# A change to a kernel

A Trainium2 kernel in raw Bass. Each change is traced through the code before it is run; then its result is given, and at the end why.

## The inputs

From the reference program:

~~~python
D_MODEL = 1024
BATCH = 1
SEQ = 512
DEPTH = 4
N_MIXERS = 3
N_A_LAYERS = (DEPTH + 2) // 3
N_B_LAYERS = (DEPTH + 1) // 3
N_C_LAYERS = DEPTH // 3
NORM_EPS = 1e-6
NEG_BIG = -1e30
LB_FLOOR = 1e-30
A_WIDTH = D_MODEL
A_HEAD_DIM = 128
A_HEADS = A_WIDTH // A_HEAD_DIM
A_CHUNK = 64
B_HEAD_DIM = 64
B_HEADS = D_MODEL // B_HEAD_DIM
B_WIDTH = B_HEADS * B_HEAD_DIM
DILATED_GROUPS = ((128, 1), (512, 4), (2048, 16))
B_N_GROUPS = len(DILATED_GROUPS)
ALIBI_MAX_EXP = 8.0
C_WIDTH = D_MODEL
C_CHUNK = 128
C_GROUPS = 8
C_GROUP_DIM = C_WIDTH // C_GROUPS
kernel_name = 'hybrid_hgrn2_dilated_gmlp'
_drawn_inputs = setup_inputs
def setup_inputs(seed: int = 0) -> dict:
    key = jax.random.key(seed)
    ks = jax.random.split(key, 16)
    nrm = jax.random.normal
    f32 = jnp.float32
    return {
        'x': nrm(ks[0], (BATCH, SEQ, D_MODEL), f32),
        'norm_w': 1.0 + 0.02 * nrm(ks[1], (DEPTH, D_MODEL), f32),
        'a_w_in': nrm(ks[2], (N_A_LAYERS, D_MODEL, 4 * A_WIDTH), f32) * D_MODEL ** -0.5,
        'a_lower_bounds': 0.1 * nrm(ks[3], (N_A_LAYERS, A_WIDTH), f32),
        'a_o_norm_w': 1.0 + 0.02 * nrm(ks[4], (N_A_LAYERS, A_HEAD_DIM), f32),
        'a_w_out': nrm(ks[5], (N_A_LAYERS, A_WIDTH, D_MODEL), f32) * A_WIDTH ** -0.5,
        'b_w_in': nrm(ks[6], (N_B_LAYERS, D_MODEL, (3 * B_N_GROUPS + 1) * B_WIDTH), f32) * D_MODEL ** -0.5,
        'b_q_norm_w': 1.0 + 0.02 * nrm(ks[7], (N_B_LAYERS, B_N_GROUPS, B_HEAD_DIM), f32),
        'b_k_norm_w': 1.0 + 0.02 * nrm(ks[8], (N_B_LAYERS, B_N_GROUPS, B_HEAD_DIM), f32),
        'b_w_out': nrm(ks[9], (N_B_LAYERS, B_WIDTH, D_MODEL), f32) * B_WIDTH ** -0.5,
        'c_w_in': nrm(ks[10], (N_C_LAYERS, D_MODEL, 3 * C_WIDTH), f32) * D_MODEL ** -0.5,
        'c_v_norm_w': 1.0 + 0.02 * nrm(ks[11], (N_C_LAYERS, C_WIDTH), f32),
        'c_v_norm_b': 0.02 * nrm(ks[12], (N_C_LAYERS, C_WIDTH), f32),
        'c_w_s': nrm(ks[13], (N_C_LAYERS, C_GROUPS, C_CHUNK, C_CHUNK), f32) * C_CHUNK ** -0.5,
        'c_b_s': 1.0 + 0.1 * nrm(ks[14], (N_C_LAYERS, C_GROUPS, C_CHUNK), f32),
        'c_w_out': nrm(ks[15], (N_C_LAYERS, C_WIDTH, D_MODEL), f32) * C_WIDTH ** -0.5,
    }
def setup_inputs(seed=0):
    import zlib
    import numpy as np
    out = dict(_drawn_inputs(seed))
    spreads = {}
    factors = {'a_lower_bounds': 8.0,
     'a_o_norm_w': 3.845,
     'b_q_norm_w': 8.0,
     'b_k_norm_w': 8.0,
     'c_v_norm_w': 8.0,
     'c_v_norm_b': 8.0}
    for name, (base, spread) in spreads.items():
        noise = np.random.default_rng([zlib.crc32(name.encode()), seed]).standard_normal(out[name].shape)
        drawn = base * np.exp(spread * noise) if base else spread * noise
        out[name] = __import__('jax').numpy.asarray(drawn.astype(out[name].dtype))
    for name, factor in factors.items():
        out[name] = (out[name] * factor).astype(out[name].dtype)
    return out
~~~

## The kernel

This version passes the check below. Parts that the changes do not touch are left out, as marked.

~~~python
from contextlib import ExitStack
import numpy as np
import concourse.bass as bass
from concourse import mybir
F32 = mybir.dt.float32
F32R = mybir.dt.float32r
U8 = mybir.dt.uint8
ALU = mybir.AluOpType
ACT = mybir.ActivationFunctionType
AX = mybir.AxisListType.X
P = 128
D = 1024
S = 512
KT = D // P
TT = S // P
HEADS = D // P
# ... lines 17 to 22 left out
B_PARTS = (0, 1, 3, 4, 5, 6, 7, 8, 2, 9)
A_CHUNKS, B_CHUNKS, OUT_CHUNKS = len(A_PARTS), len(B_PARTS), 8
# ... lines 25 to 30 left out
C_V_CHUNKS, C_UG_CHUNKS = 8, 16
# ... lines 32 to 37 left out
B_UNITS = 12
B_BANKS = B_UNITS + 2
B_TURNS = 7
QK_TURNS = (0, 1, 3, 5, 7, 9, 11)
B_SLOTS = 4
SLOT_AT = (8, 28, 44, 60, 76, 92)
# ... lines 44 to 46 left out
ACC_OF = (HEADS * A_CHUNKS, HEADS * B_BANKS, 4 * TT + C_UG_CHUNKS, HEADS * A_CHUNKS)
# ... lines 48 to 62 left out
    last = C_V_CHUNKS + C_UG_CHUNKS - 2
    return pair_ring(c) if c < last else (2, 5)[c - last]
def shape_constants():
    ident = np.eye(P, dtype=np.float32)
# ... lines 67 to 76 left out
        at = P * TT + n * 64 * TT
        masks[:, at:at + 64 * TT] = np.tile(own.astype(np.uint8), (1, TT))
    i, j = np.arange(P)[:, None], np.arange(P)[None, :]
    before = np.where(j >= i, j - i - P, MASKED)
# ... lines 81 to 89 left out
def build(nc, x, norm_w, a_w_in, a_lower_bounds, a_o_norm_w, a_w_out, b_w_in, b_q_norm_w, b_k_norm_w,
# ... lines 91 to 95 left out
    def sem(name):
        return ctx.enter_context(nc.semaphore(name))
    with ctx:
# ... lines 99 to 107 left out
        ident = sb("ident", [P, P])
# ... lines 109 to 115 left out
        def carve(start, *shape):
            n = int(np.prod(shape))
            assert start + n <= 17008
            v = scratch[:, start:start + n]
            if len(shape) == 2:
                v = v.rearrange("p (a b) -> p a b", a=shape[0])
            if len(shape) == 3:
                v = v.rearrange("p (a b c) -> p a b c", a=shape[0], b=shape[1])
            return v, start + n
        at = 0
        a_q, at = carve(at, 2, S)
        a_k, at = carve(at, 2, S)
        a_t, at = carve(at, 2, 2 * S)
        a_v, at = carve(at, 2, S)
        a_gate, at = carve(at, 2, S)
        a_sig, at = carve(at, 3, S)
        a_vt, at = carve(at, TT, P)
        a_sd, at = carve(at, TT, P)
        a_kt, at = carve(at, 3, P)
        a_st, at = carve(at, 3, P)
        a_sq, at = carve(at, TT, P)
        a_on, at = carve(at, TT, P)
        a_ss, at = carve(at, 3, TT)
        a_qk, at = carve(at, S + S // 2)
# ... lines 140 to 142 left out
        at = 0
        b_raw, at = carve(at, B_UNITS, 256)
        b_qk, at = carve(at, 6, S)
        b_v, at = carve(at, 2, 2 * TT, P)
        b_v0, at = carve(at, TT, P)
        b_vf, at = carve(at, S)
        b_g, at = carve(at, 2, S)
        b_sg, at = carve(at, S)
# ... lines 151 to 157 stand in the diff
        b_d = b_lse[:, 0]
        b_ss, at = carve(at, B_UNITS * 4)
        b_rs, at = carve(at, B_UNITS * 4)
        b_m, at = carve(at, 4 * B_SLOTS)
        b_l, at = carve(at, 4 * B_SLOTS)
        b_rl, at = carve(at, 4 * B_SLOTS)
        b_lnl, at = carve(at, 4 * B_SLOTS)
        slope = sb("slope", [P, 48])
        at = 0
        c_v, at = carve(at, TT, D)
        c_base, at = carve(at, HEADS, P)
        c_ones, at = carve(at, P)
        c_ws, at = carve(at, HEADS, P)
        c_wt, at = carve(at, HEADS, P)
        c_bs, at = carve(at, HEADS, P)
        c_sp, at = carve(at, S)
        c_x2, at = carve(at, 2, S)
        c_z, at = carve(at, 2, S)
        c_u, at = carve(at, 2, S)
        c_g, at = carve(at, 2, S)
        c_st, at = carve(at, TT, 12)
        c_mv, at = carve(at, TT, 4)
        causal, at = carve(at, P)
        ps = [ctx.enter_context(nc.psum_tensor(f"ps{n}", [P, S], F32)) for n in range(8)]
        acc = ps[0:2]
        score = ps[2:4]
        turn = ps[4:6]
# ... lines 185 to 190 left out
        s_x = [sem(f"s_x{t}") for t in range(TT)]
        s_normw = sem("s_normw")
# ... lines 193 to 198 stand in the diff
        vec_step = sem("vec_step")
        rstd_done = sem("rstd_done")
# ... lines 201 to 214 left out
        acc_ready = sem("acc_ready")
# ... lines 216 to 252 left out
        s_biased = sem("s_biased")
        m_done = sem("m_done")
        e_done = sem("e_done")
        pT_ready = sem("pT_ready")
# ... lines 257 to 259 left out
        vf_done = sem("vf_done")
# ... lines 261 to 275 left out
        bgate_done = sem("bgate_done")
# ... lines 277 to 306 left out
        def static(v):
            return isinstance(v, int)
        def iterations(eng, body, peeled=0):
            body(0, 0, True, False, False)
            body(0, 1, True, True, False)
            with eng.Fori(1, HEADS // 2 - peeled) as j:
                body(j, 0, True, True, True)
                body(j, 1, True, True, True)
            for j in range(HEADS // 2 - peeled, HEADS // 2):
                body(j, 0, True, True, True)
                body(j, 1, True, True, True)
            body(HEADS // 2, 0, False, True, True)
            body(HEADS // 2, 1, False, False, True)
        def terms(a, b):
            return ((a[0], b[0]), (a[1], b[0]), (a[0], b[1]))
        def h_part(buf, n, t, half):
            ks = slice(half * 4, half * 4 + 4)
# ... lines 324 to 337 left out
        def keys_from(u):
            return P if u == 0 else 0
# ... lines 340 to 350 left out
        def _(sp):
# ... lines 352 to 362 left out
            def load_layer(n, w, parts):
                per = len(parts)
                def body(j, par, proj, mix, end):
# ... lines 366 to 380 left out
            for n in range(layers):
# ... lines 382 to 391 left out
                if n == 2:
# ... lines 393 to 395 left out
                    sp.dma_start(c_bs, c_b_s[0:1].to_broadcast([P, HEADS, P])).then_inc(s_cvec, 16)
# ... lines 397 to 405 left out
        def _(pool):
            pool.dma_start(ident[:], c_ident).then_inc(s_ident, 16)
# ... lines 408 to 418 left out
        def _(pe):
# ... lines 420 to 449 left out
            def wide(n, k, tiles):
                pe.wait_ge(y_lo, KT * n + k + 1)
                if k == 0:
                    pe.wait_ge(lo_done, OUT0[n] + 4)
                for t in tiles:
                    last = token_step(wide_bank(n, t)[:], None, k, t)
                    if k == KT - 1:
                        last.then_inc(out_ready, 1)
# ... lines 458 to 468 left out
            def lead_in(n):
# ... lines 470 to 484 left out
                if n == 0:
                    pe.wait_ge(h_lo, 6)
                    pe.wait_ge(s_const, 16 * SMALL_CONSTANTS)
                    nc.tensor.transpose(spare[:, 0:40], vec_rows[:], ident[0:40, 0:40]).then_inc(s_vecT, 1)
                if n != 2:
                    pe.wait_ge(h_lo, 8 * n + 8)
            def v_unit(n, p, t):
# ... lines 492 to 502 left out
                last.then_inc(acc_ready, 1)
            def layer_a(n, idx):
                H0 = HEADS * idx
                def body(j, par, proj, mix, end):
# ... lines 507 to 509 left out
                    later = not static(h) or h > H0
# ... lines 511 to 518 left out
                    def scores(g):
# ... lines 520 to 530 left out
                        if g < 2:
                            cols, to = (slice(0, S), bank[:]) if g == 0 else (slice(S, S + 256), bank[:, 0:256])
# ... lines 533 to 557 left out
                    def values():
                        pe.wait_ge(sd_done, h * 8 + 8)
                        pe.wait_ge(st_step, h * 3 + 3)
                        if later:
                            pe.wait_ge(on_done, h)
                        for t in range(TT):
                            to = obank[:, t * P:(t + 1) * P]
                            last = nc.tensor.matmul(to, a_sd[:, t], a_vt[:, t], start=True, stop=(t == 0))
                            if t:
                                last = nc.tensor.matmul(to, a_q[:, prev, t * P:(t + 1) * P], a_st[:, t - 1],
                                                        start=False, stop=True)
                        last.then_inc(o_ready, 1)
# ... lines 570 to 586 left out
                    steps = {}
# ... lines 588 to 604 left out
                    for ks in range(len(A_PARTS) * KT):
                        c, k = divmod(ks, KT)
                        if proj and static(i) and i == 0 and c < 2:
                            last = feature_step(acc[c][:, 256:S], a_ring(par, c), k, slice(256, S))
                            if k == KT - 1:
                                last.then_inc(acc_ready, 1)
                        elif proj:
# ... lines 612 to 615 left out
                            if k == KT - 1:
                                last.then_inc(acc_ready, 1)
                        for step in steps.get(ks, ()):
                            step()
                iterations(pe, body)
            def layer_b(n):
                def body(j, par, proj, mix, end):
                    i = j * 2 + par
# ... lines 624 to 630 stand in the diff
                        else:
                            pe.wait_ge(vf_done, h + 1)
                        if b >= 2:
                            pe.wait_ge(qkT_done, h * B_TURNS + (b - 1))
                        elif later:
                            pe.wait_ge((w_copied, w_diff)[b], h)
                        for t in range(TT):
                            of = b_raw[:, g * 4 + t, part * P:(part + 1) * P] if b < 6 else b_vf[:, t * P:(t + 1) * P]
                            last = nc.tensor.transpose(turn[b % 2][:, t * P:(t + 1) * P], of, ident[:])
                        last.then_inc(qkT_ready, 1)
                    def scores(w):
# ... lines 642 to 644 left out
                        if w or later:
                            pe.wait_ge(s_biased, h * B_SLOTS + w)
                        for k in range(2):
# ... lines 648 to 650 left out
                            for g in (1, 2) if stream else (0,):
                                for e in range(2):
                                    head = slice(e * 64, e * 64 + 64)
                                    if stream:
                                        to, keys = slice((g - 1) * P, g * P), tile
                                    else:
                                        to, keys = slice(keys_from(u), 2 * P), slice(max(t - 1, 0) * P, (t + 1) * P)
                                    last = nc.tensor.matmul(slot_half(score[e], k)[:, to], b_qk[head, 2 * g, tile],
# ... lines 659 to 661 left out
                    def turn_p(w):
                        pe.wait_ge(p_done, h * B_SLOTS + (w + 1))
                        for e in range(2):
                            if w == 0:
                                pe.wait_ge(qkT_done, h * B_TURNS + B_TURNS)
                            else:
# ... lines 668 to 674 stand in the diff
                        pe.wait_ge(pT_act, h * B_SLOTS + (w + 1))
                        pe.wait_ge(pT_dve, h * B_SLOTS + (w + 1))
                        if w % 2 == 0 and later:
# ... lines 678 to 680 left out
                        for at in range(keys_from(w), 4 * P, P):
# ... lines 682 to 690 left out
                    def turn_lse():
                        pe.wait_ge(lse_done, h + 1)
                        pe.wait_ge(pT_act, h * B_SLOTS + B_SLOTS)
                        pe.wait_ge(pT_dve, h * B_SLOTS + B_SLOTS)
                        for stream in range(2):
                            for t in range(TT):
                                tile = slice(t * P, (t + 1) * P)
                                last = nc.tensor.transpose(turn[stream][:, tile], b_lse[:, stream, tile], ident[:])
                            last.then_inc(lseT_ready, 1)
                    def bank_free(v):
                        if v >= 2:
                            pe.wait_ge(u_act, i * 12 + (v - 1))
# ... lines 703 to 728 stand in the diff
                            bank = acc[v % 2]
                            if k == 0:
# ... lines 731 to 736 left out
                            else:
                                g, t = divmod(v, TT)
                                half = b_half(par, g) * HALF
                                parts = 3 if g else 2
# ... lines 741 to 749 stand in the diff
                    pe.wait_ge(h_lo, 8 * n + 8)
                    for g in range(HEADS):
                        last = nc.tensor.transpose(turn[g // 4][:, g % 4 * P:(g % 4 + 1) * P], c_ws[:, g], ident[:])
                    last.then_inc(cwT_ready, 1)
                def weight_sums():
                    pe.wait_ge(cwT_done, 1)
                    pe.wait_ge(c_ones_done, 1)
                    for half in range(2):
                        last = nc.tensor.matmul(turn[half][:], c_ones, c_wt[:, half * 4:half * 4 + 4],
# ... lines 759 to 769 left out
                for p in range(LAYER_IN[n] // 2):
# ... lines 771 to 779 left out
                    for c in range(2):
# ... lines 781 to 789 left out
                        last.then_inc(acc_ready, 1)
# ... lines 791 to 810 left out
        def _(act):
# ... lines 812 to 821 left out
            def split_out(n, chunks):
                for c in chunks:
                    at = OUT0[n] + c
                    split_hi(at % RAW, 16 * (at // RAW + 1), OUT_RING[c], None)
# ... lines 826 to 829 left out
            def square(n, t):
# ... lines 831 to 839 left out
                nc.scalar.activation(stat[:, 4 + t:5 + t], stat[:, t:t + 1], ACT.Sqrt, scale=1.0 / D,
                                     bias=eps[:]).then_inc(root_done, 1)
# ... lines 842 to 873 left out
            def split_y(n, k):
                act.wait_ge(y_done, KT * n + k + 1)
                nc.scalar.activation(op_hi[:, k], y[:, k], ACT.Copy).then_inc(y_hi, 1)
# ... lines 877 to 881 left out
            def layer_a(n, idx):
                H0, A0, per = HEADS * idx, ACC0[n], len(A_PARTS)
                def body(j, par, proj, mix, end):
                    i = j * 2 + par
                    h = i + (H0 - 1)
                    later = not static(h) or h > H0
                    if mix:
                        act.wait_ge(acc_ready, i * 4 + A0)
# ... lines 890 to 903 left out
                    if proj:
# ... lines 905 to 907 left out
                        else:
                            act.wait_ge(acc_ready, i * 4 + A0)
                        split_chunks(IN0[n], per, j, par, (2, 3), a_ring)
                        act.wait_ge(acc_ready, i * 4 + (A0 + 1))
# ... lines 912 to 917 left out
                        act.wait_ge(acc_ready, i * 4 + (A0 + 2))
# ... lines 919 to 933 left out
                    if proj:
                        act.wait_ge(acc_ready, i * 4 + (A0 + 3))
# ... lines 936 to 938 left out
                    if mix:
# ... lines 940 to 945 left out
                        if not static(h) or h > 0:
                            act.wait_ge(rs_done, h)
                        nc.scalar.activation(a_ss[:, 1], a_ss[:, 0], ACT.Sqrt, scale=1.0 / P,
                                             bias=eps[:]).then_inc(oroot_done, 1)
                iterations(act, body)
            def layer_b(n):
                B0, per = ACC0[n], len(B_PARTS)
                def body(j, par, proj, mix, end):
                    i = j * 2 + par
# ... lines 955 to 961 stand in the diff
                        g, part = divmod(b, 2)
                        col = 18 + 3 * part + g
                        of, to = turn[b % 2][:], b_qk[:, b]
                        if g == 0:
                            of, to = by_residue(turn[b % 2]), by_token(to)
                        nc.scalar.activation(to, of, ACT.Copy, scale=vec[:, col:col + 1]).then_inc(qkT_done, 1)
                    def v_out():
                        act.wait_ge(qkT_ready, h * B_TURNS + B_TURNS)
                        if later:
# ... lines 971 to 984 stand in the diff
                        act.wait_ge(pT_ready, h * 8 + (2 * w + 1))
                        if w or later:
                            act.wait_ge(bo_ready, h * B_SLOTS + w)
                        first = keys_from(w)
                        nc.scalar.activation(b_pt[:, 0, first:], turn[0][:, first:], ACT.Copy).then_inc(pT_act, 1)
                    def log_sums():
                        act.wait_ge(e_done, h * 16 + 16)
                        if later:
                            act.wait_ge(lse_done, h)
                        nc.scalar.activation(b_lnl, b_l, ACT.Ln).then_inc(lnl_done, 1)
                    def weight_copy():
                        act.wait_ge(lseT_ready, h * 2 + 1)
                        if later:
                            act.wait_ge(mg_mul, h)
                        nc.scalar.activation(b_w, turn[0][:], ACT.Copy).then_inc(w_copied, 1)
                    def weight():
                        act.wait_ge(w_diff, h + 1)
                        nc.scalar.activation(b_w, b_w, ACT.Sigmoid, scale=-1.0).then_inc(w_sig, 1)
                    def dilated_out():
                        act.wait_ge(bo_ready, h * B_SLOTS + B_SLOTS)
                        if later:
                            act.wait_ge(mg_add, h)
                        nc.scalar.activation(by_token(b_t), by_residue(spare), ACT.Copy).then_inc(t_copied, 1)
                    def gate_sigmoid():
                        act.wait_ge(bgate_done, h + 1)
                        if later:
                            act.wait_ge(y_done, h + KT * n)
                        nc.scalar.activation(b_sg, b_g[:, prev], ACT.Sigmoid).then_inc(sg_done, 1)
                    def unit(u):
                        bank = acc[u % 2]
                        act.wait_ge(acc_ready, i * B_BANKS + (B0 + u + 1))
# ... lines 1016 to 1018 left out
                        if u == TT and not (static(i) and i < 2):
                            act.wait_ge(bo_ready, i * B_SLOTS - B_SLOTS)
# ... lines 1021 to 1023 left out
                    def group0_v():
                        act.wait_ge(acc_ready, i * B_BANKS + (B0 + B_UNITS + 1))
                        if mix:
                            act.wait_ge(qkT_ready, h * B_TURNS + B_TURNS)
                        nc.scalar.activation(by_token(b_vf), by_residue(acc[0]), ACT.Copy).then_inc(vf_done, 1)
                    def gate():
                        act.wait_ge(acc_ready, i * B_BANKS + (B0 + B_UNITS + 2))
                        if not (static(i) and i < 2):
                            act.wait_ge(bg_done, i - 1)
                        nc.scalar.activation(by_token(b_g[:, par]), by_residue(acc[1]), ACT.Copy).then_inc(bgate_done, 1)
                    def roots():
                        act.wait_ge(u_dve, i * 12 + 12)
                        if not (static(i) and i == 0):
                            act.wait_ge(qn_done, i * 3)
                        nc.scalar.activation(b_rs, b_ss, ACT.Sqrt, scale=1.0 / 64, bias=eps[:]).then_inc(broot_done, 1)
                    def chunks(cs, free):
# ... lines 1040 to 1045 stand in the diff
                            split_out(n, (c,))
                        else:
                            split_chunks(IN0[n], per, j if par == 0 else j + 1, 1 - par, (c,), b_ring)
                    plan = []
                    if proj:
                        first = static(i) and i == 0
# ... lines 1052 to 1058 stand in the diff
                        plan.append((41, lambda: chunks((7,), None)))
                        plan.append((49, lambda: chunks((8,), None)))
                        plan.append((66, lambda: chunks((9,), 8)))
                        plan.append((74, lambda: next_chunk(0)))
                        plan.append((82, lambda: next_chunk(1)))
                        if static(i) and i == HEADS - 1:
                            plan.append((98.2, lambda: act.wait_ge(acc_ready, i * B_BANKS + (B0 + B_UNITS))))
                            plan.append((98.3, lambda: split_out(n, (2, 3))))
# ... lines 1067 to 1069 left out
                        plan.append((112, gate))
                        plan.append((99, roots))
                    if mix:
# ... lines 1073 to 1091 stand in the diff
            def layer_c(n):
                C0 = ACC0[n]
                def weights_out():
                    act.wait_ge(cwT_ready, 1)
                    for half in range(2):
                        last = nc.scalar.activation(c_wt[:, half * 4:half * 4 + 4],
                                                    turn[half][:].rearrange("p (g c) -> p g c", g=4), ACT.Copy)
# ... lines 1099 to 1106 left out
                for p in range(LAYER_IN[n] // 2):
                    def next_pair():
# ... lines 1109 to 1111 left out
                        else:
                            act.wait_ge(acc_ready, before)
# ... lines 1114 to 1118 left out
                    if p < 4:
                        for t in range(TT):
                            u = 4 * p + t
                            act.wait_ge(acc_ready, C0 + u + 1)
# ... lines 1123 to 1126 left out
                    if p == 4:
                        for t in range(TT):
                            act.wait_ge(cms_done, t + 1)
                            nc.scalar.activation(c_mv[:, t, 2:3], c_mv[:, t, 1:2], ACT.Sqrt,
                                                 bias=eps[:]).then_inc(croot_done, 1)
                    g = p - 4
                    act.wait_ge(acc_ready, C0 + 16 + 2 * g + 1)
                    gelu(16 + g, acc[0][:], S)
                    act.wait_ge(acc_ready, C0 + 16 + 2 * g + 2)
# ... lines 1136 to 1160 left out
        def _(dve):
# ... lines 1162 to 1167 left out
            def split_lo_out(n, c):
                split_lo((OUT0[n] + c) % RAW, OUT_RING[c], OUT0[n] + c)
# ... lines 1170 to 1197 left out
            def split_y(n, k):
                dve.wait_ge(y_hi, KT * n + k + 1)
                nc.vector.tensor_tensor(op_lo[:, k], y[:, k], op_hi[:, k].bitcast(F32),
                                        ALU.subtract).then_inc(y_lo, 1)
            def residual(n):
                def add(u):
                    if u < WIDE:
                        t, cols, of = u, slice(0, 512), wide_bank(n, u)[:]
                    else:
                        b, t = NARROW[u - WIDE]
                        cols, of = slice(512 + b * 256, 768 + b * 256), acc[u % 2][:, 0:256]
                    dve.wait_ge(out_ready, OUT_UNITS * n + u + 1)
                    nc.vector.tensor_tensor(xt[:, t, cols], xt[:, t, cols], of, ALU.add).then_inc(x_new, 1)
# ... lines 1211 to 1227 left out
            def bounds():
                steps = [0]
                def step(ins):
                    steps[0] += 1
                    ins.then_inc(bound_step, 1)
                    dve.wait_ge(bound_step, steps[0])
# ... lines 1234 to 1253 left out
            def layer_a(n, idx):
# ... lines 1255 to 1259 left out
                def body(j, par, proj, mix, end):
# ... lines 1261 to 1263 left out
                    later = not static(h) or h > H0
                    def gate():
                        dve.wait_ge(g_act, h + 1)
                        nc.vector.tensor_tensor(a_gate[:, prev], acc[1][:], a_sig[:, 1], ALU.mult).then_inc(gate_done, 1)
# ... lines 1268 to 1316 left out
                    def keep(g):
# ... lines 1318 to 1322 left out
                        else:
                            m = 1 << (g - 1)
                            to = a_sd.rearrange("p t (b u m) -> p (t b) u m", u=2, m=m)[:, :, 1, :]
                            mask = a_mask[:, S + (g - 1) * 256:S + g * 256].rearrange("p (b m) -> p b m", m=m)
                            of = score[g % 2][:, 0:256].rearrange("p (b m) -> p b m", m=m)
# ... lines 1328 to 1340 left out
                    def o_norm():
                        dve.wait_ge(sq_done, h + 1)
                        nc.vector.tensor_reduce(a_ss[:, 0], a_sq, AX, ALU.add).then_inc(oms_done, 1)
# ... lines 1344 to 1351 left out
                    def into_y():
                        dve.wait_ge(oT_ready, h)
                        nc.vector.scalar_tensor_tensor(y[:, i - 2], turn[1][:], vec[:, 16 + idx:17 + idx],
                                                       a_gate[:, par], ALU.mult, ALU.mult).then_inc(y_done, 1)
# ... lines 1356 to 1391 left out
            def layer_b(n):
                B0 = ACC0[n]
                dve.wait_ge(s_dist, 16)
                def body(j, par, proj, mix, end):
# ... lines 1396 to 1398 left out
                    later = not static(h) or h > 0
                    def unit(u):
# ... lines 1401 to 1407 left out
                        nc.vector.tensor_reduce(b_ss[:, u * 4:u * 4 + 4], b_sq.rearrange("p (c d) -> p c d", c=4),
                                                AX, ALU.add).then_inc(u_dve, 1)
                    def norm_qk():
# ... lines 1411 to 1413 left out
                        for g in range(3):
                            q = b_raw[:, g * 4:g * 4 + 4].rearrange("p t (c d) -> p (t c) d", c=4)
                            r = b_rs[:, g * 16:g * 16 + 16].unsqueeze(2).to_broadcast([P, 16, 64])
# ... lines 1417 to 1424 stand in the diff
                                to = slice((g - 1) * P, g * P) if stream else slice(0, 2 * P)
                                dist = b_dist[:, 2 * P * stream:][:, to]
# ... lines 1427 to 1461 stand in the diff
                    def p_out(w):
                        dve.wait_ge(pT_ready, h * 8 + (2 * w + 2))
                        if w or later:
                            dve.wait_ge(bo_ready, h * B_SLOTS + w)
                        first = keys_from(w)
                        nc.vector.tensor_copy(b_pt[:, 1, first:], turn[1][:, first:]).then_inc(pT_dve, 1)
                    def log_weights():
                        dve.wait_ge(lnl_done, h + 1)
                        dve.wait_ge(m_done, h * B_SLOTS + B_SLOTS)
                        if later:
                            dve.wait_ge(lseT_ready, h * 2)
                        nc.vector.tensor_tensor(b_lse.rearrange("p s (c d) -> p (s c) d", d=64),
                                                b_lnl.unsqueeze(2).to_broadcast([P, 16, 64]),
                                                b_m.unsqueeze(2).to_broadcast([P, 16, 64]),
                                                ALU.subtract).then_inc(lse_done, 1)
                    def weight_difference():
                        dve.wait_ge(lseT_ready, h * 2 + 2)
                        dve.wait_ge(w_copied, h + 1)
                        nc.vector.tensor_tensor(by_token(b_w), by_residue(turn[1]), by_token(b_w),
                                                ALU.subtract).then_inc(w_diff, 1)
                    def merge_subtract():
                        dve.wait_ge(bo_ready, h * B_SLOTS + 2)
                        dve.wait_ge(t_copied, h + 1)
                        nc.vector.tensor_tensor(b_d, obank[:], b_t, ALU.subtract).then_inc(mg_sub, 1)
                    def gate():
                        dve.wait_ge(sg_done, h + 1)
                        nc.vector.tensor_tensor(b_sg, b_sg, b_g[:, prev], ALU.mult).then_inc(bg_done, 1)
                    def into_y():
                        dve.wait_ge(mg_sub, h + 1)
                        dve.wait_ge(w_sig, h + 1)
                        nc.vector.tensor_tensor(b_d, b_d, b_w, ALU.mult).then_inc(mg_mul, 1)
                        dve.wait_ge(mg_mul, h + 1)
                        nc.vector.tensor_tensor(b_d, b_d, b_t, ALU.add).then_inc(mg_add, 1)
# ... lines 1495 to 1500 stand in the diff
                            plan.append((8 * u + 8.5, lambda u=u: unit(u)))
                        plan.append((101, norm_qk))
                        for c, at in ((3, 6.0), (4, 12.0), (5, 36.0), (6, 40.0), (7, 45.0), (8, 53.0), (9, 69.0)):
                            plan.append((at, lambda c=c: split_lo_chunk(IN0[n], len(B_PARTS), j, par, c, b_ring)))
                        if not (static(i) and i == 0):
                            plan.append((3.0, lambda: split_lo_chunk(IN0[n], len(B_PARTS), j, par, 2, b_ring)))
                        if static(i) and i == HEADS - 1:
                            for c, at in ((0, 78.0), (1, 86.0), (2, 102.0), (3, 103.0)):
                                plan.append((at, lambda c=c: split_lo_out(n, c)))
                        else:
# ... lines 1511 to 1522 stand in the diff
                        plan.append((88, weight_difference))
# ... lines 1524 to 1532 stand in the diff
            def layer_c(n):
                nc.vector.memset(c_ones, 1.0).then_inc(c_ones_done, 1)
                dve.wait_ge(s_cvec, 48)
                nc.vector.tensor_tensor(c_ws, c_ws, causal.unsqueeze(1).to_broadcast([P, HEADS, P]),
                                        ALU.mult).then_inc(cw_masked, 1)
                def bases():
                    dve.wait_ge(c_sums_ready, 1)
                    for g in range(HEADS):
                        last = nc.vector.scalar_tensor_tensor(c_base[:, g], turn[g // 4][:, g % 4 * P:(g % 4 + 1) * P],
                                                              vec[:, 32 + g:33 + g], c_bs[:, g], ALU.mult, ALU.add)
                    last.then_inc(c_base_done, 1)
                def gelu(u, bank, width, to, meanwhile=()):
# ... lines 1545 to 1555 left out
                    nc.vector.tensor_tensor(to, z, bank, ALU.mult).then_inc(gelu_done, 1)
# ... lines 1557 to 1656 left out
~~~

## The check

Each version is built for the chip and then run in the instruction-level simulator with its race detector on. The run must end, and the outputs must be finite and agree with the reference within bounds. A version can fail by a data race, a semaphore race, a deadlock, NaN or inf, wrong values, a read of memory that it has not written, or a refusal by the build. The simulator fills memory that was never written with NaN and refuses most reads of bytes that still belong to an earlier tile.

## Change 1, to the kernel above

~~~diff
--- before.py
+++ after.py
@@ -151,7 +151,9 @@
         b_w, at = carve(at, S)
         b_t, at = carve(at, S)
         b_sq, at = carve(at, 256)
-        b_s, at = carve(at, 2, 2, 256)
+        b_s0, at = carve(at, 2, 2, 256)
+        b_s1, at = carve(at, 2, 2, 256)
+        b_s = (b_s0, b_s1)
         b_pt, at = carve(at, 2, S)
         b_dist, at = carve(at, 4 * P)
         b_lse, at = carve(at, 2, S)
@@ -193,6 +195,7 @@
         raw_landed = [sem(f"raw_landed{n}") for n in range(RAW)]
         hi_done = sem("hi_done")
         lo_done = sem("lo_done")
+        h_free = sem("h_free")
         s_vecT = sem("s_vecT")
         s_bact = sem("s_bact")
         bound_step = sem("bound_step")
@@ -624,7 +627,7 @@
                     h = i - 1
                     prev = 1 - par
                     later = not static(h) or h > 0
-                    def turn_qk(b):
+                    def turn_qk(b, h=h, later=later):
                         g, part = divmod(b, 2)
                         if b < 6:
                             pe.wait_ge(qn_done, h * 3 + (g + 1))
@@ -668,7 +671,7 @@
                                 pe.wait_ge((pT_act, pT_dve)[e], h * B_SLOTS + w)
                             for at in range(keys_from(w), 4 * P, P):
                                 k, key = divmod(at, 2 * P)
-                                last = nc.tensor.transpose(turn[e][:, at:at + P], b_s[:, k, e, key:key + P], ident[:])
+                                last = nc.tensor.transpose(turn[e][:, at:at + P], b_s[w % 2][:, k, e, key:key + P], ident[:])
                             last.then_inc(pT_ready, 1)
                     def values(w):
                         stream = w // 2
@@ -703,26 +706,62 @@
                             pe.wait_ge(u_dve, i * 12 + (v - 1))
                         elif not (static(i) and i == 0):
                             pe.wait_ge((vf_done, bgate_done)[v], i)
+                    def first_half(*ks):
+                        for k in ks:
+                            if k == 0:
+                                pe.wait_ge(vf_done, h + 1)
+                                pe.wait_ge(bgate_done, h + 1)
+                            wide(n, k, (0, 1))
+                    def second_half(*ks):
+                        pe.wait_ge(s_biased, h * B_SLOTS + B_SLOTS)
+                        for k in ks:
+                            wide(n, k, (2, 3))
+                    if mix and not proj:
+                        scores(0)
+                        turn_qk(2)
+                        turn_qk(3)
+                        first_half(0)
+                        turn_qk(4)
+                        scores(1)
+                        turn_qk(5)
+                        first_half(1, 2)
+                        turn_qk(6)
+                        first_half(3)
+                        turn_p(0)
+                        scores(2)
+                        first_half(4)
+                        turn_p(1)
+                        values(0)
+                        scores(3)
+                        first_half(5)
+                        values(1)
+                        first_half(6)
+                        turn_p(2)
+                        second_half(0)
+                        values(2)
+                        second_half(1)
+                        turn_p(3)
+                        second_half(2, 3)
+                        turn_lse()
+                        values(3)
+                        second_half(4, 5, 6)
+                        return
                     steps = {}
                     if mix:
                         for b in range(B_TURNS):
                             steps.setdefault(QK_TURNS[b], []).append(lambda b=b: turn_qk(b))
                         for s in range(B_SLOTS + 2):
                             at = steps.setdefault(SLOT_AT[s], [])
+                            if s < B_SLOTS:
+                                at.append(lambda w=s: scores(w))
                             if 1 <= s <= B_SLOTS:
                                 at.append(lambda w=s - 1: turn_p(w))
                             if s >= 2:
                                 at.append(lambda w=s - 2: values(w))
-                            if s < B_SLOTS:
-                                at.append(lambda w=s: scores(w))
-                            if not proj:
-                                tiles = (0, 1) if s < 3 else (2, 3)
-                                for k in ((1, 2), (3, 4), (5, 6), (), (0, 1, 2), (4, 5, 6))[s]:
-                                    at.append(lambda k=k, tiles=tiles: wide(n, k, tiles))
                         steps[86] = [turn_lse]
-                        if not proj:
-                            steps[4] = [lambda: wide(n, 0, (0, 1))]
-                            steps[86].insert(0, lambda: wide(n, 3, (2, 3)))
+                    if static(i) and i == HEADS - 1:
+                        steps[106] = [lambda: turn_qk(0, i, True)]
+                        steps[109] = [lambda: turn_qk(1, i, True)]
                     for ks in range(B_BANKS * KT):
                         v, k = divmod(ks, KT)
                         if proj:
@@ -741,9 +780,11 @@
                                 last = token_step(bank[:, 0:parts * P], slice(half, half + parts), k, t)
                             if k == KT - 1:
                                 last.then_inc(acc_ready, 1)
+                            elif v == B_BANKS - 1 and static(i) and i == HEADS - 1:
+                                last.then_inc(h_free, 1)
                         for step in steps.get(ks, ()):
                             step()
-                iterations(pe, body)
+                iterations(pe, body, peeled=1)
             def layer_c(n):
                 def turn_weights():
                     pe.wait_ge(cw_masked, 1)
@@ -955,7 +996,7 @@
                     h = i - 1
                     later = not static(h) or h > 0
                     prev = 1 - par
-                    def qk_out(b):
+                    def qk_out(b, h=h, later=later):
                         act.wait_ge(qkT_ready, h * B_TURNS + (b + 1))
                         if later:
                             act.wait_ge(s_ready, h * 8)
@@ -971,14 +1012,14 @@
                             act.wait_ge(bo_ready, h * B_SLOTS - 2)
                         nc.scalar.activation(b_v0, turn[0][:].rearrange("p (t c) -> p t c", t=TT),
                                              ACT.Copy).then_inc(qkT_done, 1)
-                    def exps(w):
+                    def exps(w, units):
                         act.wait_ge(m_done, h * B_SLOTS + (w + 1))
                         if later:
                             act.wait_ge(l_done, h * B_SLOTS + (w + 1 - B_SLOTS))
-                        for k in range(2):
+                        for k in units:
                             u = 2 * w + k
                             for e in range(2):
-                                p = b_s[:, k, e, keys_from(u):]
+                                p = b_s[w % 2][:, k, e, keys_from(u):]
                                 nc.scalar.activation(p, p, ACT.Exp, bias=b_m[:, 2 * u + e:2 * u + e + 1],
                                                      accum_out=b_l[:, 2 * u + e:2 * u + e + 1]).then_inc(e_done, 1)
                     def p_out(w):
@@ -1040,6 +1081,36 @@
                         if free is not None:
                             act.wait_ge(acc_ready, i * B_BANKS + (B0 + free))
                         split_chunks(IN0[n], per, j, par, cs, b_ring)
+                    def freed_y(k):
+                        act.wait_ge(h_free, k + 1)
+                        split_y(n, k)
+                    if mix and not proj:
+                        both = (0, 1)
+                        qk_out(2)
+                        qk_out(3)
+                        freed_y(4)
+                        exps(0, both)
+                        qk_out(4)
+                        qk_out(5)
+                        v_out()
+                        exps(1, both)
+                        p_out(0)
+                        freed_y(5)
+                        split_out(n, (4,))
+                        p_out(1)
+                        exps(2, both)
+                        freed_y(6)
+                        split_out(n, (5,))
+                        p_out(2)
+                        exps(3, both)
+                        log_sums()
+                        p_out(3)
+                        gate_sigmoid()
+                        weight_copy()
+                        dilated_out()
+                        weight()
+                        split_out(n, (6,))
+                        return
                     def next_chunk(c):
                         act.wait_ge(acc_ready, i * B_BANKS + (B0 + 8))
                         if static(i) and i == HEADS - 1:
@@ -1052,7 +1123,7 @@
                         if first:
                             plan.append((1, lambda: act.wait_ge(out_ready, OUT_UNITS)))
                         else:
-                            plan.append((1.5, lambda: chunks((2,), -2)))
+                            plan.append((2.5, lambda: chunks((2,), -2)))
                         plan.append((4.5, lambda: chunks((3,), None)))
                         plan.append((9.5, lambda: chunks((4,), None)))
                         plan.append((33, lambda: chunks((5, 6), 4)))
@@ -1073,19 +1144,19 @@
                         for b in range(B_TURNS):
                             plan.append((QK_TURNS[b] + 1, v_out if b == 6 else lambda b=b: qk_out(b)))
                         for w in range(B_SLOTS):
-                            plan.append((SLOT_AT[w] + 4, lambda w=w: exps(w)))
+                            plan.append((SLOT_AT[w] + 4, lambda w=w: exps(w, (0,) if w == 0 else (0, 1))))
                             plan.append((SLOT_AT[w + 1] + 0.8, lambda w=w: p_out(w)))
+                        plan.append((16.1, lambda: exps(0, (1,))))
                         plan.append((68, log_sums))
                         plan.append((87, weight_copy))
                         plan.append((93, dilated_out))
                         plan.append((69, gate_sigmoid))
                         plan.append((89, weight))
-                    if mix and not proj:
-                        plan.append((0.1, lambda: act.wait_ge(acc_ready, B0 + ACC_OF[n])))
-                        for k, at in enumerate((0.2, 4.2, 6.5, 15, 16, 31.5, 32)):
-                            plan.append((at, lambda k=k: split_y(n, k)))
-                        for c in (4, 5, 6):
-                            plan.append((9 * c + 7, lambda c=c: split_out(n, (c,))))
+                    if static(i) and i == HEADS - 1:
+                        plan.append((107, lambda: qk_out(0, i, True)))
+                        plan.append((110, lambda: qk_out(1, i, True)))
+                        for k in range(4):
+                            plan.append((111 + k / 10, lambda k=k: freed_y(k)))
                     for _, step in sorted(plan, key=lambda p: p[0]):
                         step()
                 iterations(act, body, peeled=1)
@@ -1417,8 +1488,9 @@
                             nc.vector.tensor_tensor(q, q, r, ALU.mult).then_inc(qn_done, 1)
                     def bias(w):
                         stream = w // 2
-                        if w or later:
-                            dve.wait_ge(pT_ready, h * 8 + 2 * w)
+                        to_s = b_s[w % 2]
+                        if w > 1 or later:
+                            dve.wait_ge(pT_ready, h * 8 + 2 * (w - 1))
                         for e in range(2):
                             dve.wait_ge(s_ready, h * 8 + (2 * w + e + 1))
                             for g in (1, 2) if stream else (0,):
@@ -1427,35 +1499,37 @@
                                 ratio = slope[:, bass.ds(h * 2 + (16 * g + e), 1)]
                                 of = score[e][:].rearrange("p (k c) -> p k c", k=2)
                                 if w == 0:
-                                    nc.vector.scalar_tensor_tensor(b_s[:, 0, e, P:], dist[:, P:], ratio, of[:, 0, P:],
+                                    nc.vector.scalar_tensor_tensor(to_s[:, 0, e, P:], dist[:, P:], ratio, of[:, 0, P:],
                                                                    ALU.mult, ALU.add)
-                                    last = nc.vector.scalar_tensor_tensor(b_s[:, 1, e], dist, ratio, of[:, 1],
+                                    last = nc.vector.scalar_tensor_tensor(to_s[:, 1, e], dist, ratio, of[:, 1],
                                                                           ALU.mult, ALU.add)
                                 else:
                                     dist = dist.unsqueeze(1).to_broadcast([P, 2, dist.shape[1]])
-                                    last = nc.vector.scalar_tensor_tensor(b_s[:, :, e, to], dist, ratio, of[:, :, to],
+                                    last = nc.vector.scalar_tensor_tensor(to_s[:, :, e, to], dist, ratio, of[:, :, to],
                                                                           ALU.mult, ALU.add)
                         last.then_inc(s_biased, 1)
+                    def peak(w):
+                        of = b_s[w % 2]
                         dve.wait_ge(s_biased, h * B_SLOTS + (w + 1))
                         if w == 0:
-                            nc.vector.tensor_reduce(b_m[:, 0:2], b_s[:, 0, :, P:], AX, ALU.max, negate=True)
-                            last = nc.vector.tensor_reduce(b_m[:, 2:4], b_s[:, 1], AX, ALU.max, negate=True)
+                            nc.vector.tensor_reduce(b_m[:, 0:2], of[:, 0, :, P:], AX, ALU.max, negate=True)
+                            last = nc.vector.tensor_reduce(b_m[:, 2:4], of[:, 1], AX, ALU.max, negate=True)
                         else:
-                            last = nc.vector.tensor_reduce(b_m[:, 4 * w:4 * w + 4], b_s.rearrange("p k e c -> p (k e) c"),
+                            last = nc.vector.tensor_reduce(b_m[:, 4 * w:4 * w + 4], of.rearrange("p k e c -> p (k e) c"),
                                                            AX, ALU.max, negate=True)
                         last.then_inc(m_done, 1)
                     def normalise(w):
-                        of = slice(4 * w, 4 * w + 4)
+                        of, p = slice(4 * w, 4 * w + 4), b_s[w % 2]
                         dve.wait_ge(e_done, h * 16 + (4 * w + 4))
                         nc.vector.reciprocal(b_rl[:, of], b_l[:, of]).then_inc(l_done, 1)
                         dve.wait_ge(l_done, h * B_SLOTS + (w + 1))
                         if w == 0:
-                            nc.vector.tensor_tensor(b_s[:, 0, :, P:], b_s[:, 0, :, P:],
+                            nc.vector.tensor_tensor(p[:, 0, :, P:], p[:, 0, :, P:],
                                                     b_rl[:, 0:2].unsqueeze(2).to_broadcast([P, 2, P]), ALU.mult)
-                            last = nc.vector.tensor_tensor(b_s[:, 1], b_s[:, 1],
+                            last = nc.vector.tensor_tensor(p[:, 1], p[:, 1],
                                                            b_rl[:, 2:4].unsqueeze(2).to_broadcast([P, 2, 2 * P]), ALU.mult)
                         else:
-                            p = b_s.rearrange("p k e c -> p (k e) c")
+                            p = p.rearrange("p k e c -> p (k e) c")
                             last = nc.vector.tensor_tensor(p, p, b_rl[:, of].unsqueeze(2).to_broadcast([P, 4, 2 * P]),
                                                            ALU.mult)
                         last.then_inc(p_done, 1)
@@ -1495,6 +1569,36 @@
                         dve.wait_ge(mg_add, h + 1)
                         dve.wait_ge(bg_done, h + 1)
                         nc.vector.tensor_tensor(y[:, h], b_d, b_sg, ALU.mult).then_inc(y_done, 1)
+                    if mix and not proj:
+                        bias(0)
+                        peak(0)
+                        split_y(n, 3)
+                        bias(1)
+                        normalise(0)
+                        peak(1)
+                        split_y(n, 4)
+                        p_out(0)
+                        normalise(1)
+                        bias(2)
+                        peak(2)
+                        split_y(n, 5)
+                        p_out(1)
+                        bias(3)
+                        normalise(2)
+                        peak(3)
+                        split_lo_out(n, 4)
+                        split_y(n, 6)
+                        p_out(2)
+                        normalise(3)
+                        split_lo_out(n, 5)
+                        log_weights()
+                        p_out(3)
+                        gate()
+                        weight_difference()
+                        merge_subtract()
+                        into_y()
+                        split_lo_out(n, 6)
+                        return
                     plan = []
                     if proj:
                         for u in range(B_UNITS):
@@ -1511,12 +1615,10 @@
                             nj = j if par == 0 else j + 1
                             for c, at in ((0, 78.0), (1, 86.0)):
                                 plan.append((at, lambda c=c: split_lo_chunk(IN0[n], len(B_PARTS), nj, 1 - par, c, b_ring)))
-                    if mix and not proj:
-                        for c, at in ((4, 48.0), (5, 57.0), (6, 66.0)):
-                            plan.append((at, lambda c=c: split_lo_out(n, c)))
                     if mix:
                         for w in range(B_SLOTS):
                             plan.append((SLOT_AT[w] + 0.5, lambda w=w: bias(w)))
+                            plan.append((SLOT_AT[w] + 0.6, lambda w=w: peak(w)))
                             plan.append((SLOT_AT[w] + 11, lambda w=w: normalise(w)))
                             plan.append((SLOT_AT[w + 1] + 0.9, lambda w=w: p_out(w)))
                         plan.append((72, log_weights))
@@ -1524,9 +1626,9 @@
                         plan.append((94, merge_subtract))
                         plan.append((73, gate))
                         plan.append((95, into_y))
-                    if mix and not proj:
-                        for k, at in enumerate((0.6, 4.6, 7, 17, 17.2, 33, 33.2)):
-                            plan.append((at, lambda k=k: split_y(n, k)))
+                    if static(i) and i == HEADS - 1:
+                        for k in range(3):
+                            plan.append((111 + k / 10, lambda k=k: split_y(n, k)))
                     for _, step in sorted(plan, key=lambda p: p[0]):
                         step()
                 iterations(dve, body, peeled=1)
~~~

### Trace

1. Hunks in order.
- Carve: `b_s` becomes the tuple `b_s0`, `b_s1`; `b_pt`, `b_dist`, `b_lse` and the small buffers move up 1024 floats.
- New semaphore `h_free`.
- `turn_qk` takes `h` and `later` as defaults; `turn_p` reads `b_s[w % 2]`.
- PE: a straight-line body for `mix and not proj` (i=8), `scores` first in each slot, head 7's `turn_qk(0)` and `turn_qk(1)` at ks 106 and 109 of i=7, `h_free` increments, `peeled=1`.
- ACT: `qk_out` defaults, `exps(w, units)`, `freed_y`, a straight-line i=8, chunk 2 moved from 1.5 to 2.5, and the `acc_ready` wait at 0.1 removed.
- DVE: `bias` loosened and split from `peak`, `normalise` by parity, a straight-line i=8, `split_y` 0..2 at the end of i=7.

2. Space. 3072 (raw) + 3072 (qk) = 6144; `b_v` 8192; `b_v0` 8704; `b_vf` 9216; `b_g` 10240; `b_sg` 10752; `b_w` 11264; `b_t` 11776; `b_sq` 12032; `b_s0` 13056; `b_s1` 14080; `b_pt` 15104; `b_dist` 15616; `b_lse` 16640; `b_ss` and `b_rs` 16736; four of 16 give 16800. That is 67200 bytes against 68032, so the assert holds. The printed A carves end at 11276 (140 to 142 are left out) and C ends at 13120, so the moved `b_dist` clears the printed ones. `causal` at 12992..13120 touches `b_s0` and `b_s1`; the wait before its load is left out, but `b_s1`'s last reader, `turn_p(3)`, precedes `values(3)`, the last reader of the `b_pt` that lay there.

3. Is `b_s` protected with two buffers? `bias(w)` waits `pT_ready >= h*8 + 2*(w-1)`. For h=3: w=0 waits 22 = 2*8+6, which is `turn_p(2)` of head 2, the last reader of `b_s0`. w=1 waits 24, head 2's `turn_p(3)`, the reader of `b_s1`. w=2 waits 26, this head's `turn_p(0)`. w=3 waits 28, `turn_p(1)`. At h=0 w=0 and w=1 need nothing. The counts match the parity.

4. Could an unwritten byte be read? `b_s0[:, 0, :, :P]` is skipped by bias 0, and also by `peak`, `exps` (`keys_from(0)` = P), `normalise` and `turn_p(0)`. `b_s1` is first filled at w=1, where `to` is 0:256 for both k. Nothing is read early.

5. `peak` waits `s_biased` h*4+w+1 and increments `m_done`; `exps` waits `m_done` before rewriting in place. The split `exps(0,(0,))` and `exps(0,(1,))` give two `e_done` increments each, still four before `normalise(0)` waits h*16+4. The ACT order 12, then 16.1, sits before `p_out(0)` at 28.8.

6. Slot order: scores(s), turn_p(s-1), values(s-2). `scores(s)` waits `s_biased` h*4+s, thus bias(s-1), which needs only `turn_p(s-3)`, issued in slot s-2. No cycle. DVE runs bias(s) at +0.5, then `p_out(s-1)` at +0.9, whose `turn_p(s-1)` follows `scores(s)` on PE and needs only the earlier `normalise(s-1)`.

7. Peeling: HEADS/2 = 4, so Fori covers j=1,2; j=3 gives static i=6,7. Without it `static(i) and i == HEADS - 1` would never hold on PE; now it holds at i=7, as it already does on ACT and DVE.

8. Early turns at i=7, h=7. `turn_qk(0)` waits `qn_done` 22; six earlier heads plus i=6 give 21, and `norm_qk` at DVE 101 gives 22..24. It needs `roots` (ACT 99), which needs bank 11 (ks 95), before ks 106. It also waits `w_copied` 7 (ACT 87) and, for b=1, `w_diff` 7 (DVE 88); both are head 6's readers of the turn banks, whose last writes were `turn_lse` at 86. `qk_out(0, 7, True)` waits `qkT_ready` 50 and `s_ready` 56, all scores of head 6, so `b_qk[:,0]` is free. The default `h` is overridden in both engines alike. These cannot stall.

9. `h_free`. At v=13, k=0..6 increments it (k=7 takes `acc_ready`), reaching 7; the largest wait is 7. Bank 13 is the last loop trip to use part k. The Trainium skill states that matmuls complete in program order, so the increment follows the earlier banks' reads too. ACT then overwrites `op_hi[:,k]`; DVE writes `op_lo[:,k]` after `y_hi`, which follows. ACT's waits at 111..111.3 need `h_free` 4, ks 107, behind only ks 106. `y_done` needed is 9..12, done long before.

10. Removed wait `acc_ready, B0 + ACC_OF[n]` at ACT 0.1. Who now guards the ring slots written by `split_out(n,(4,))`? `gate` at 112 of i=7 waits `acc_ready` i*14+B0+14, the same total, and ACT is strict FIFO. Who guards acc banks against `wide`? `first_half(0)` waits `vf_done` 8 and `bgate_done` 8. For tiles 2,3 `second_half` waits `s_biased` 32; `wide_bank` itself is left out, and that wait agrees with the score banks.

11. i=8 (h=7) by hand. PE `scores(0)`: `s_biased` 28 held; its `qkT_done` line lies in 642 to 644, left out. A demand of 51 (group 0 only) is met by i=7; anything above would block, since `turn_qk(2)` follows. Group 0 uses only `b_qk` 0 and 1, so 51 is what the data require. `turn_qk(2)`, `(3)`: `qkT_done` 50, 51. DVE `bias(0)`: `pT_ready` 54, `s_ready` 57,58; `peak(0)`; ACT `exps(0)` gets `m_done` 29. `split_y(3)` has `y_hi` 12 from i=7. `first_half(0)`: `y_lo` 9. `turn_qk(4)`: 52. `scores(1)`: `s_biased` 29. `turn_qk(5)`: 53. `turn_qk(6)`: 54 from `qk_out(4)`, after `exps(0)` on ACT. `first_half(3)`: `y_lo` 12.

12. Continuing. `turn_p(0)`: `p_done` 29 from `normalise(0)`, `qkT_done` 56 from `v_out`; both ahead. `first_half(4)`: `y_lo` 13, DVE's `split_y(4)` before its `p_out(0)`. `turn_p(1)`: `p_done` 30, DVE past `p_out(0)`. `scores(3)`: `s_biased` 31, `bias(2)` needs `scores(2)`, issued. `first_half(5)`: `y_lo` 14, from ACT `freed_y(5)` after `p_out(0)`. `values(1)`: DVE `p_out(1)` follows `split_y(5)` and waits `bo_ready` 29 from `values(0)`. `first_half(6)`: `y_lo` 15, after `normalise(2)`, fed by ACT `exps(2)` after `p_out(1)`, then `freed_y(6)`. `split_lo_out(4)` follows ACT's `split_out(4)`. `turn_p(2)`, `values(2)`, `turn_p(3)` need `normalise(3)`, which needs `exps(3)`, after ACT `p_out(2)`. `turn_lse` needs `log_weights`, fed by `log_sums`. `weight_copy`, `weight_difference`, `dilated_out` (after `values(3)`), `weight`, `into_y` run in dependency order. No cycle appears.

13. Coverage of the output product: tiles (0,1) take k 0..6 and tiles (2,3) take 0; 1; 2,3; 4,5,6, the same as before; k=7 was and stays elsewhere. The early `return`s skip only plan or step loops that would issue this head's steps a second time. Other transposes between the groups go to other banks, so `start` on the wide banks disturbs no open sum.

14. Forecast. No fault was found. The riskiest access is ACT writing `op_hi[:,k]` during i=7 while PE still projects; `act.wait_ge(h_free, k + 1)` closes it. Residual doubt lies in the left-out wait in `scores` and in `wide_bank`. A pass is expected.

Verdict before the run: it passes the check (chance of passing: 82 in 100).

### Result

The version passed the check. It also gave the right result on a Trainium2 chip.

## Why change 1 passed

A near version deadlocked:

~~~text
DeadlockException: Deadlock detected!
simulate(): machine quiescent with 8 timeline(s) still parked — deadlock:
  Core 0: ACT waits for PE, PE waits for ACT.
  The program has branches, so an instruction said to be still to come may never run.
  Core 0: ACT is stuck at I-8303 (EventSemaphore, just before kernel.py:1008): qkT_ready (Sem170) is 49 and must be >= 50. PE I-3959 (Matmult, kernel.py:642) would add 1, but comes 9 instructions after I-3949, where PE is stuck; 4 more instructions would add to it.
[cut]
~~~

From that version to this one:

~~~diff
--- before.py
+++ after.py
@@ -785,5 +785,5 @@
                         for step in steps.get(ks, ()):
                             step()
-                iterations(pe, body)
+                iterations(pe, body, peeled=1)
             def layer_c(n):
                 def turn_weights():
~~~

The easiest place to break is the agreement between engines on whether i=7 is a Python integer. `iterations(pe, body, peeled=1)` keeps it: `HEADS // 2` is 4, so the Fori covers j=1 and 2, and j=3 is unrolled with static i=6 and 7. `if static(i) and i == HEADS - 1` then emits `turn_qk(0, i, True)`, `turn_qk(1, i, True)` and the `h_free` increments on PE, as ACT's already peeled body expects.

The near version lacks that argument. Its Fori also covers j=3, so PE omits these steps without any build error. The message fits: heads 0 to 6 give 7*7 = 49 on `qkT_ready`, while ACT's `qk_out(0, i, True)` needs 7*7+1 = 50. The message counts five increments still to come, I-3959 and four more, which match `turn_qk(2)` to `turn_qk(6)` in the last body. PE is stuck at I-3949 before them, likely in `scores(0)`, first in that body, whose `qkT_done` wait is not printed.

The missing `h_free` increments would also leave `freed_y` waiting; not run, since ACT stops earlier.

The deciding rule comes from the code: with a Fori of several trips, as here, a static test selects code only in trips emitted outside the Fori, and j=3 is outside it on PE with `peeled=1` but not without that argument. The message confirms the count.

The trace in hindsight. The forecast was right. Step 7 decided it: with `peeled=1` "now it holds at i=7"; steps 8 and 9 added the counts 50 and 7.

False words in step 6: `bias(s-1)` "needs only `turn_p(s-3)`". It also waits on `s_ready` from `scores(s-1)`, issued one slot before `scores(s)`, so no cycle follows. Also in step 6, `turn_p(s-1)` "needs only the earlier `normalise(s-1)`": it also waits on `qkT_done` for w=0, or `pT_act` and `pT_dve` later, which earlier steps supply.

False in step 12: "`turn_p(2)`, `values(2)`, `turn_p(3)` need `normalise(3)`". Only `turn_p(3)` does: `turn_p(2)` waits on `normalise(2)` through `p_done` 31, and `values(2)` on both engines' `p_out(2)`. As written it would be a cycle, since `exps(3)` follows ACT's `p_out(2)`, which needs `turn_p(2)`.

Steps 10 and 11 rested on left-out lines: `wide_bank` and the `qkT_done` wait in `scores`, guessed as 51. The passing run settles that these do not block or race in the checker.

To carry over. When steps are added under a test that an index is static, check on every engine that this trip is peeled from the hardware loop, and count the increments against the partner engine's waits.
